# A change to a kernel

A Trainium2 kernel in raw Bass. Each change is traced through the code before it is run; then its result is given, and at the end why.

## The inputs

From the reference program:

~~~python
D_MODEL = 1024
BATCH = 1
SEQ = 2048
DEPTH = 2
DEC_BATCH = 8
DEC_SEQ = 4
PAST_LEN = 1024
PAGE_SIZE = 128
N_A_LAYERS = DEPTH // 2
N_B_LAYERS = DEPTH - N_A_LAYERS
D_A = 2 * D_MODEL
POOL_WINDOWS = (2, 4, 8, 16)
N_POOL_GROUPS = len(POOL_WINDOWS)
G_A = D_A // N_POOL_GROUPS
POOL_BUF = max(POOL_WINDOWS) - 1
N_HEADS = 8
HEAD_DIM = D_MODEL // N_HEADS // 2
KD = 2 * HEAD_DIM
VD = 2 * HEAD_DIM
D_B = N_HEADS * VD
Q_BLOCK = 128
SCALE = HEAD_DIM ** -0.5
EPS = 1e-6
kernel_name = 'yoco_pool_diffattn_decode_step'
_drawn_inputs = setup_inputs
def setup_inputs(seed: int = 0) -> dict:
    key = jax.random.key(seed)
    ks = jax.random.split(key, 32)
    n_pages = PAST_LEN // PAGE_SIZE
    n_used = DEC_BATCH * n_pages
    n_pool = (n_used * 5) // 4
    nrm = jax.random.normal
    f32 = jnp.float32
    page_table = jax.random.permutation(ks[0], n_pool)[:n_used].astype(jnp.int32).reshape(DEC_BATCH, n_pages)
    return {
        'x_prompt': nrm(ks[1], (BATCH, SEQ, D_MODEL), f32),
        'x_sample': nrm(ks[2], (DEC_BATCH, DEC_SEQ, D_MODEL), f32),
        'cache_k': nrm(ks[3], (n_pool, PAGE_SIZE, N_HEADS, KD), f32),
        'cache_v': nrm(ks[4], (n_pool, PAGE_SIZE, N_HEADS, VD), f32),
        'state_pool': nrm(ks[5], (N_A_LAYERS, DEC_BATCH, POOL_BUF, D_A), f32),
        'page_table': page_table,
        'norm_a_g': 1.0 + 0.02 * nrm(ks[6], (N_A_LAYERS, D_MODEL), f32),
        'w_in_a': nrm(ks[7], (N_A_LAYERS, D_MODEL, 2 * D_A), f32) * D_MODEL ** -0.5,
        'w_map_a': nrm(ks[8], (N_A_LAYERS, N_POOL_GROUPS, G_A, G_A), f32) * G_A ** -0.5,
        'scale_a': 1.0 + 0.02 * nrm(ks[9], (N_A_LAYERS, D_A), f32),
        'w_out_a': nrm(ks[10], (N_A_LAYERS, D_A, D_MODEL), f32) * D_A ** -0.5,
        'norm_kv_g': 1.0 + 0.02 * nrm(ks[11], (D_MODEL,), f32),
        'w_kv': nrm(ks[12], (D_MODEL, N_HEADS * (KD + VD)), f32) * D_MODEL ** -0.5,
        'norm_b_g': 1.0 + 0.02 * nrm(ks[13], (N_B_LAYERS, D_MODEL), f32),
        'w_in_b': nrm(ks[14], (N_B_LAYERS, D_MODEL, 2 * D_B), f32) * D_MODEL ** -0.5,
        'lambda_q1': 0.1 * nrm(ks[15], (N_B_LAYERS, HEAD_DIM), f32),
        'lambda_k1': 0.1 * nrm(ks[16], (N_B_LAYERS, HEAD_DIM), f32),
        'lambda_q2': 0.1 * nrm(ks[17], (N_B_LAYERS, HEAD_DIM), f32),
        'lambda_k2': 0.1 * nrm(ks[18], (N_B_LAYERS, HEAD_DIM), f32),
        'subln_g': 1.0 + 0.02 * nrm(ks[19], (N_B_LAYERS, VD), f32),
        'w_out_b': nrm(ks[20], (N_B_LAYERS, D_B, D_MODEL), f32) * D_B ** -0.5,
        'norm_f_g': 1.0 + 0.02 * nrm(ks[21], (D_MODEL,), f32),
    }
def setup_inputs(seed=0):
    import zlib
    import numpy as np
    out = dict(_drawn_inputs(seed))
    spreads = {}
    factors = {'norm_a_g': 2.753,
     'scale_a': 5.222,
     'norm_kv_g': 2.834,
     'norm_b_g': 5.712,
     'lambda_q1': 2.794,
     'lambda_k1': 3.835,
     'lambda_q2': 2.983,
     'lambda_k2': 6.024,
     'subln_g': 8.0,
     'norm_f_g': 2.721}
    for name, (base, spread) in spreads.items():
        noise = np.random.default_rng([zlib.crc32(name.encode()), seed]).standard_normal(out[name].shape)
        drawn = base * np.exp(spread * noise) if base else spread * noise
        out[name] = __import__('jax').numpy.asarray(drawn.astype(out[name].dtype))
    for name, factor in factors.items():
        out[name] = (out[name] * factor).astype(out[name].dtype)
    return out
~~~

## The kernel

This version passes the check below. Parts that the changes do not touch are left out, as marked.

~~~python
import math
from contextlib import ExitStack
import numpy as np
import concourse.bass as bass
from concourse import mybir
ALU = mybir.AluOpType
ACT = mybir.ActivationFunctionType
F32 = mybir.dt.float32
F32R = mybir.dt.float32r
I32 = mybir.dt.int32
AX_X = mybir.AxisListType.X
ds = bass.ds
P = 128
EPS = 1e-6
class Chain:
    def __init__(self, engine, sem, base, steps=None):
        self.engine, self.sem, self.base, self.n, self.steps = engine, sem, base, 0, steps
    def done(self, instruction):
# ... lines 19 to 27 left out
class Memory:
    def __init__(self, nc, ctx, part):
        self.nc, self.ctx, self.part, self.sems, self.held = nc, ctx, part, [], ExitStack()
    def sb(self, name, shape, dt=F32):
        return self.ctx.enter_context(self.nc.sbuf_tensor(f"{self.part}_{name}", shape, dt))
    def ps(self, name, shape, dt=F32):
        return self.ctx.enter_context(self.nc.psum_tensor(f"{self.part}_{name}", shape, dt))
    def sem(self, name):
        s = self.held.enter_context(self.nc.semaphore(f"{self.part}_{name}"))
        self.sems.append(s)
        return s
    def block(self):
        return self.ctx.enter_context(self.nc.Block())
    def clear(self, engine, part=slice(None)):
        for s in self.sems[part]:
            engine.sem_clear(s)
    def clear_all(self):
        with self.nc.Block() as block:
            @block.gpsimd
            def _(pool):
                self.clear(pool, slice(0, None, 5))
            @block.scalar
            def _(act):
                self.clear(act, slice(1, None, 5))
            @block.vector
            def _(dve):
                self.clear(dve, slice(2, None, 5))
            @block.tensor
            def _(pe):
                self.clear(pe, slice(3, None, 5))
            @block.sync
            def _(sp):
                self.clear(sp, slice(4, None, 5))
# ... lines 61 to 69 left out
class Norm:
    def __init__(self, m, blocks, ident, place, slots, junk, small, banks, gain, width, first_in=None, joined=None, ready=False):
        self.ready = ready
        self.joined, self.joined_in = joined, m.sem("norm_joined_in") if joined else None
        self.blocks, self.ident, self.place, self.slots, self.junk = blocks, ident, place, slots, junk
        self.banks, self.gain, self.width = banks, gain, width
# ... lines 76 to 82 stand in the diff
    def slot(self, b):
        return self.slots[b % len(self.slots)]
    def load(self, sp, b):
        src, n = self.blocks[b]
        ring = len(self.slots)
        if b >= ring:
            sp.wait_ge(self.turned, 2 * (b - ring + 1))
        if b == 0 and self.joined:
            row, more = self.joined
            sp.dma_start(self.slot(b)[row:n, :], more).then_inc(self.joined_in, 16)
            n = row
        sp.dma_start(self.slot(b)[0:n, :], src).then_inc(self.x_in[b % ring], 16)
        if b == 0 and self.gain:
            sp.dma_start(self.gain[0], self.gain[1].partition_broadcast(P)).then_inc(self.gain_in, 16)
    def square(self, act, b):
        if b == 0 and self.ready:
            act.sem_inc(self.summed, 1)
            return
        n = self.blocks[b][1]
        ring = len(self.slots)
        act.wait_ge(self.x_in[b % ring], 16 * (b // ring) + 16)
# ... lines 104 to 110 left out
    def root(self, act, b):
        if b == 0 and self.ready:
            act.sem_inc(self.rooted, 1)
# ... lines 114 to 120 left out
    def clear(self, dve):
        dve.memset(self.ss[:, :], 0.0).then_inc(self.cleared, 1)
    def average(self, dve, b):
        if b == 0 and self.ready:
            dve.sem_inc(self.averaged, 1)
# ... lines 126 to 131 left out
    def apply(self, dve, b):
        if b == 0 and self.ready:
            dve.sem_inc(self.inverted, 1)
            dve.sem_inc(self.scaled, 1)
# ... lines 136 to 172 left out
    def low(self, dve, b):
# ... lines 174 to 185 left out
class PoolLayer:
    def __init__(self, nc, ctx, D, K, even, parts, blocks, block_at):
        self.nc, self.ctx, self.D, self.K, self.parts = nc, ctx, D, K, parts
        m = self.m = Memory(nc, ctx, "pool")
        self.KC = KC = D["w_in_a"].shape[1] // P
        NG = D["w_map_a"].shape[1]
# ... lines 192 to 206 left out
        HD = D["lambda_q1"].shape[1]
# ... lines 208 to 213 left out
        R, S = parts[-1][2], D["x_prompt"].shape[1]
        self.blocks = [(blocks[-1][0], 2 * R), *blocks]
        self.block_at = [(-1, 0), *block_at]
        self.turn_banks = []
        self.norm = Norm(m, self.blocks, K["ident"], self.place, banks=self.turn_banks, slots=rows,
                         junk=m.sb("junk", [P, KC * P]), small=m.sb("stats", [P, -(-4 * len(self.blocks) // P) * P]),
                         gain=(gain[:, :], D["norm_a_g"][0]), width=KC * P, joined=(R, D["x_prompt"][0, S - R:S, :]))
    def place(self, b):
# ... lines 222 to 225 left out
    def load_w(self, sp, kind, q):
        g = q % self.NG
        src = self.columns(self.D["w_mix"], g * self.GA) if kind == "u" else self.columns(
            self.D["w_in_a"][0], self.DA + g * self.GA)
        sp.dma_start(self.wst[kind][:, :, :], src).then_inc(self.w_in_sem[kind], 16)
    def raw(self, g):
        return self.wst["uz"[g % 2]]
    def load_raw(self, sp, g, ks=slice(None)):
        first = g == 0 and ks.start == 0
        src = self.columns(self.D["w_in_a"][0], g * self.GA)
        sp.dma_start(self.raw(g)[:, ks, :], src[:, ks, :]).then_inc(self.raw_in[self.NG if first else g], 16)
    def load_map(self, sp, g):
        src = self.D["w_map_a"][0][g:g + 1].rearrange("o (k p) n -> p (o k) n", p=P)
        sp.dma_start(self.wmap[g % 2][:, :, :], src).then_inc(self.map_in[g % 2], 16)
    def run(self, nxt):
        nc, D, K, parts = self.nc, self.D, self.K, self.parts
        m, norm = self.m, self.norm
        KC, DA, NG, GA, GC = self.KC, self.DA, self.NG, self.GA, self.GC
        PN = len(parts)
        R = parts[-1][2]
# ... lines 246 to 254 left out
        NBLK = len(self.blocks)
# ... lines 256 to 412 left out
        def _(pool):
            ident, win = K["ident"], K["win"]
            pool.memset(ident[:, :], 0.0).then_inc(ident_made, 1)
# ... lines 416 to 429 left out
        def _(act):
# ... lines 431 to 480 left out
            def take(n):
# ... lines 482 to 485 left out
                if kind == "z":
                    if k >= 2:
                        act.wait_ge(taken_dve, k - 1)
                    N, NCH, CW = chunks(kind, p)
# ... lines 490 to 498 left out
                before = K["zeros"] if p == 0 else K["carry"][(p - 1) % 2]
# ... lines 500 to 541 left out
        def _(dve):
# ... lines 543 to 611 left out
            def gate(n):
                p, g, q, i, kind, j = at(n)
                k = q * GC + j
                N = parts[p][1]
# ... lines 616 to 642 left out
            def norm_step(b, step):
# ... lines 644 to 649 left out
                elif step == 2 and b == 0:
                    for i in range(2):
                        dve.wait_ge(norm.hi, i + 1)
                        dve.sem_inc(norm.lo, 1)
# ... lines 654 to 682 left out
        def _(pe):
# ... lines 684 to 704 left out
            def rows_step(g, k):
# ... lines 706 to 724 left out
                if k == 4:
# ... lines 726 to 728 left out
                    pe.transpose(ut_bank, urow[:, 0:P], K["ident"][:, :]).then_inc(u_turned, 1)
# ... lines 730 to 738 left out
                if k == 7:
                    pe.wait_ge(m_copied, g + 1)
                    pe.transpose(ut_bank, mrow[:, :], K["ident"][:, :]).then_inc(m_turned, 1)
# ... lines 742 to 752 left out
            for n in range(NT):
# ... lines 754 to 763 left out
                _, NCH, CW = chunks(kind, p)
# ... lines 765 to 774 left out
class OutLayer:
    def __init__(self, nc, ctx, D, full, rest, rows_x, early):
        self.nc, self.ctx, self.D, self.full, self.rest, self.rows_x = nc, ctx, D, full, rest, rows_x
        w = D["w_out_a"][0]
        self.KC, self.N = w.shape[0] // P, w.shape[1]
# ... lines 780 to 784 left out
        self.gst = [early[:, g0 + i * n:g0 + (i + 1) * n].rearrange("p (k n) -> p k n", k=self.KC) for i in range(2)]
# ... lines 786 to 797 left out
    def run(self, nxt, before):
        nc, D, m = self.nc, self.D, self.m
        full, rest, rows_x, KC, N, LK = self.full, self.rest, self.rows_x, self.KC, self.N, self.LK
        wst, gst, w_sem, g_sem, load_g = self.wst, self.gst, self.w_sem, self.g_sem, self.load_g
# ... lines 802 to 807 stand in the diff
        acc = [m.ps(f"acc{i}", [P, N]) for i in range(2)]
        gs = m.sb("g_sample", [P, KC, rest])
        xr = m.sb("x_sample", [P, QN])
        sample_acc = m.ps("sample_acc", [P, QN])
        x_sem, out_sem = ([m.sem(f"{n}{i}") for i in range(2)] for n in ("x_in", "out"))
        row, row_stats, junk = nxt.slots[0], m.sb("row_stats", [P, 4]), self.gst[0][:, :, :].rearrange("p k n -> p (k n)")
# ... lines 814 to 825 left out
        def _(sp):
# ... lines 827 to 854 left out
            nxt.load_w(sp, 0)
            step(0, 1, True, True)
            sp.wait_ge(sample_added, 1)
            for j in range(CG):
                sp.dma_start(D["x1"][full * P:full * P + rest, j * QN:(j + 1) * QN], xr[j * rest:(j + 1) * rest, :]
# ... lines 860 to 862 left out
                step(i, 1, True, True)
            step(pairs - 2, 0, False, True)
# ... lines 865 to 874 stand in the diff
                act.wait_ge(g_sem[s], 16 * i + 16)
                if not (isinstance(i, int) and i == 0):
# ... lines 877 to 890 left out
            act.wait_ge(nxt.row_sem, 16)
            act.wait_ge(g_lo, full)
            act.activation(junk[:, 0:N], row[:, :], ACT.Square, accum_out=row_stats[:, 0:1]).then_inc(row_squared, 1)
# ... lines 894 to 896 left out
        def _(dve):
# ... lines 898 to 927 left out
            dve.tensor_scalar(row_stats[:, 1:2], row_stats[:, 0:1], 1.0 / N, EPS, ALU.mult, ALU.add).then_inc(row_mean, 1)
# ... lines 929 to 973 left out
class Project:
    def __init__(self, nc, ctx, D, K, early, slot, parts, blocks, block_at, gains):
        self.nc, self.ctx, self.D, self.K, self.parts, self.blocks, self.block_at = nc, ctx, D, K, parts, blocks, block_at
        self.gains = gains
        m = self.m = Memory(nc, ctx, "proj")
        self.KC = D["w_kv"].shape[0] // P
# ... lines 980 to 983 left out
        n = self.KC * self.CN
# ... lines 985 to 991 stand in the diff
        src = kd[1].rearrange("(k p) n -> p k n", p=P)[:, :, c0:c0 + self.CN]
        sp.dma_start(self.wst[w % 2][:, :, :], src).then_inc(self.w_sem[w % 2], 16)
    def place(self, b):
        p, col = self.block_at[b]
        return (*self.x[p % 2], col) if col < self.CN else (*self.rest, 0)
    def run(self, even, nxt, before):
        nc, D, K, m, parts, blocks, KC, CN = self.nc, self.D, self.K, self.m, self.parts, self.blocks, self.KC, self.CN
        units, gains, wst, w_sem = self.units, self.gains, self.wst, self.w_sem
        CT = CN // P
        PN, NUN = len(parts), len(units)
        R = parts[-1][2]
# ... lines 1003 to 1008 left out
        NBLK = len(blocks)
        odd = [m.sb(f"odd_x_{n}", [P, KC, CN], F32R) for n in ("hi", "lo")]
# ... lines 1011 to 1017 stand in the diff
        acc = [m.ps(f"acc{i}", [P, CN]) for i in range(NS)]
        self.turn_banks += [m.ps(f"turn{i}", [P, KC // 2, P]) for i in range(2)]
        key_bank = m.ps("turn_keys", [P, CT, P])
# ... lines 1021 to 1028 stand in the diff
            m.sem(n) for n in ("hi", "lo", "mm", "taken_act", "taken_dve", "k_turned", "t_hi", "t_lo", "x_sample_made"))
        block = m.block()
        first_block = [min(b for b, (q, _) in enumerate(self.block_at) if q == p) for p in range(PN)] + [NBLK]
# ... lines 1032 to 1045 left out
        for n in range(len(steps)):
# ... lines 1047 to 1049 left out
            plan.append((stores[s], last_k[s]))
# ... lines 1051 to 1061 left out
        def wait_taken(eng, n):
            if kind(n) == "z":
                eng.wait_ge(taken_act, by_act[n + 1])
            else:
# ... lines 1066 to 1076 stand in the diff
        def norm_block(p, u):
            if p + 1 == PN or not 1 <= u <= first_block[p + 2] - first_block[p + 1]:
# ... lines 1079 to 1081 left out
        def _(sp):
            def store_turned(n):
# ... lines 1084 to 1087 left out
                for part, t in (("hi", th), ("lo", tl)):
                    dst = D[f"{name}T_{part}"]
# ... lines 1090 to 1095 left out
            def store_rows(n):
# ... lines 1097 to 1107 left out
                if name in "kv":
                    dst = D[name + "_prompt"][r0:r0 + rn, cols]
# ... lines 1110 to 1118 stand in the diff
                if b == 0 and w + 2 < NWU:
                    sp.wait_ge(lo, (w + 1) * KC)
# ... lines 1121 to 1123 left out
                if b == 0:
                    c = norm_block(p, u + 1)
                    if c is not None:
                        norm.load(sp, c)
                if p == PN - 1 and u == NUN // 2 + 1 and b == 0:
                    done = max(d for x, d in t_index.items() if steps[x][0] < p or steps[x][1] < NUN // 2)
                    for s in range(NR):
                        sp.wait_ge(t_out[s], 32 * len(range(s, done + 1, NR)))
                    sp.wait_ge(mm, step_at[PN - 1, 0, order[PN - 1][0]])
                    sp.wait_ge(norm.turned, 2 * NBLK)
                    nxt.first_loads(sp)
                if transposed(n):
                    store_turned(n)
                else:
                    store_rows(n)
# ... lines 1139 to 1148 stand in the diff
            stored, last = plan[n]
            if stored:
# ... lines 1151 to 1158 left out
        def _(act):
# ... lines 1160 to 1182 left out
            split(0, range(KC // 2, KC))
            norm.high(act, 1)
# ... lines 1185 to 1190 stand in the diff
                    split(w + 1, PIECES[b])
                if kind(n) == "z":
# ... lines 1193 to 1207 left out
        def _(dve):
# ... lines 1209 to 1219 left out
            def turned_low(n):
# ... lines 1221 to 1225 left out
                if transposed(n):
                    dve.wait_ge(t_lo, d + 1)
                    dve.sem_inc(taken_dve, 1)
            norm.clear(dve)
            norm.scale(dve, 0)
            norm.scale(dve, 1)
            norm.low(dve, 0)
            split(0, range(0, KC // 2))
            norm.scale(dve, 2)
            split(0, range(KC // 2, KC))
            norm.low(dve, 1)
# ... lines 1237 to 1242 stand in the diff
                    split(w + 1, PIECES[b])
                if transposed(n):
                    turned_low(n)
                elif kind(n) != "z":
# ... lines 1247 to 1255 left out
                if c is not None and b == 3:
                    norm.low(dve, c)
                    if c == NBLK - 1:
# ... lines 1259 to 1317 left out
QUAD = 4
class FirstHead:
# ... lines 1320 to 1326 stand in the diff
        self.kk = tile[:, 0:2 * S].rearrange("p (c s) -> p c s", c=2)
        self.qx = tile[:, 2 * S:4 * S].rearrange("p (c s) -> p c s", c=2)
        self.sem = self.m.sem("in")
    def first_loads(self, sp):
        HD = self.HD
        for name, dst, top, bottom in (("kT", self.kk, "hi", "lo"), ("qT", self.qx, "lo", "hi")):
            for part, rows in ((top, slice(0, HD)), (bottom, slice(HD, P))):
# ... lines 1334 to 1340 stand in the diff
        pool.iota(self.dist, [[1, S]], base=P - S, channel_multiplier=-1).then_inc(made, 1)
        pool.wait_ge(made, 1)
# ... lines 1343 to 1346 left out
class FirstPages:
    def __init__(self, nc, ctx, D, S, R, H, kp, vp):
        self.D, self.S, self.R, self.H = D, S, R, H
        NB, self.NPG = D["page_table"].shape
        m = self.m = Memory(nc, ctx, "pages")
        self.kp, self.vp = (t[:, :].rearrange("p (g n) -> p g n", g=self.NPG) for t in (kp, vp))
        self.table = m.sb("table", [1, NB * self.NPG], I32)
        self.qrow, self.krow = m.sb("q_rows", [R, H * P]), m.sb("k_rows", [R, H * P])
        self.tab_in, self.row_in = m.sem("tab_in"), m.sem("row_in")
        self.k_in, self.v_in = ([m.sem(f"{n}_in{i}") for i in range(self.NPG)] for n in "kv")
        self.V_FIRST = self.NPG // 2
    def first_rows(self, sp):
        sp.dma_start(self.table[:, :], self.D["page_table"].rearrange("(o b) g -> o (b g)", o=1)).then_inc(self.tab_in, 16)
        sp.dma_start(self.qrow[:, :], self.D["q_rows"][self.S:self.S + self.R, :]).then_inc(self.row_in, 16)
        sp.dma_start(self.krow[:, :], self.D["k_sample"]).then_inc(self.row_in, 16)
    def load(self, sp, name, b, g):
        cache, dst, sem = {"k": (self.D["cache_k"], self.kp, self.k_in), "v": (self.D["cache_v"], self.vp, self.v_in)}[name]
        n = sp.value_load(self.table[0:1, ds(b * self.NPG + g, 1)], min_val=0, max_val=cache.shape[0] - 1)
        sp.dma_start(dst[:, g, :], cache[ds(n, 1), :, :, :].rearrange("o p h d -> (o p) (h d)")).then_inc(sem[g], 16)
def attention(nc, D, K, S, H, head0, early, slot, nxt, before):
    NB = S // P
    HD = K["HD"]
# ... lines 1369 to 1373 left out
    NX, NG = 6, 5
    NSC, NAT = 3, 4
# ... lines 1376 to 1388 left out
    def group(u, g):
        j, far = blocks_of(u)
        near = -(-(j + 1) // QUAD)
        r, g = (0, g) if g < near else (1, g - near)
# ... lines 1393 to 1398 left out
    with ExitStack() as ctx:
        m = Memory(nc, ctx, "attn")
        m.sems.append(head0.sem)
        kk = [head0.kk, m.sb("k_hi_lo", [P, 2, S], F32R)]
        qx = [head0.qx, m.sb("q_lo_hi", [P, 2, S], F32R)]
# ... lines 1404 to 1420 stand in the diff
        (scored, reduced, expd, combined, turned, taken, applied, o_done, seq, bias_ok, passed, pool_passed) = (
            m.sem(n) for n in ("scored", "reduced", "expd", "combined", "turned", "taken", "applied", "o_done", "seq",
# ... lines 1423 to 1425 left out
        def _(sp):
            KINDS = (("kT", kk, "hi", "lo"), ("qT", qx, "lo", "hi"), ("qT", qs, "hi", "lo"))
            def load_kq(h, n, cols, sem):
                name, dst, top, bottom = KINDS[n // 2]
                part, rows = ((top, slice(0, HD)), (bottom, slice(HD, P)))[n % 2]
                src = D[f"{name}_{part}"][h * P:(h + 1) * P, cols].rearrange("(c p) s -> p c s", c=2)
                sp.dma_start(f32(dst[h % 2][rows, :, cols]), src).then_inc(sem, 16)
            def load_v(h):
                src = D["v_prompt"][:, h * P:(h + 1) * P].rearrange("(b p) n -> p b n", p=P)
                sp.dma_start(v[h % 2][:, :, :], src).then_inc(v_sem[h % 2], 16)
            def store(u):
                h = u // NP
                for r in range(2):
                    qb = blocks_of(u)[r]
                    sp.wait_ge(o_done, 2 * u + r + 1)
                    sp.dma_start(D["o_rows"][qb * P:(qb + 1) * P, h * P:(h + 1) * P], ost[u % 2][:, r, :]
# ... lines 1442 to 1447 stand in the diff
            load_v(1)
            nxt.first_rows(sp)
            for u in range(NU):
                store(u)
                h, n = divmod(u + 1, NP)
                if 1 <= h < H - 1:
                    if n == 0:
                        sp.wait_ge(scored, h * NP * NX)
                    if n < 6:
                        load_kq(h + 1, n, slice(0, S), kq_in[(h + 1) % 2])
                    elif n == 6:
                        sp.wait_ge(applied, h * NP * NG)
                        load_v(h + 1)
                elif h == H - 1:
                    if n == 0:
                        sp.wait_ge(nxt.tab_in, 16)
                        sp.wait_ge(scored, h * NP * NX)
                    if n < nxt.NPG // 2:
                        nxt.load(sp, "k", 0, 2 * n)
                        nxt.load(sp, "k", 0, 2 * n + 1)
                    elif n == nxt.NPG // 2:
                        sp.wait_ge(applied, h * NP * NG)
                        sp.wait_ge(reduced, h * NP * NX)
                        sp.wait_ge(bias_ok, H)
                        for g in range(nxt.V_FIRST):
                            nxt.load(sp, "v", 0, g)
            for s in out_sem:
                sp.wait_ge(s, 16 * NU)
# ... lines 1476 to 1482 stand in the diff
                    pool.wait_ge(reduced, h * NP * NX)
                pool.sem_inc(pool_passed, 1)
                pool.tensor_scalar(bias[(h + 1) % 2][:, :], bias[h % 2][:, :], 2.0 ** (-8.0 / H), None, ALU.mult
                                   ).then_inc(bias_ok, 1)
        @block.tensor
        def _(pe):
            def score(u, x):
# ... lines 1490 to 1494 left out
                qb = blocks_of(u)[r]
# ... lines 1496 to 1502 stand in the diff
                if idx >= 2:
# ... lines 1504 to 1510 stand in the diff
                    pe.matmul(out[:, o:o + w], qx[a][:, c, q], keys, start=True, stop=False)
                    last = pe.matmul(out[:, o:o + w], q_again, keys, start=False, stop=True)
                last.then_inc(scored, 1)
            def turn(u, g):
# ... lines 1515 to 1522 left out
                for kb in kbs:
                    last = pe.transpose(t_ps[idx % 2][:, kb % QUAD, :], sc[u % NSC][:, 0, a0 + kb * P:a0 + (kb + 1) * P],
                                        K["ident"][:, :])
# ... lines 1526 to 1558 left out
        def _(act):
            def exp(u, i):
                if not 0 <= u < NU:
                    return
                s, r, c = u % NSC, i // 2, i % 2
                x = i + 2 * r
                act.wait_ge(reduced, u * NX + x + 1)
                part = sc[s][:, c, span(u, r)]
                act.activation(part, part, ACT.Exp, scale=-1.0, bias=low[s][:, x:x + 1],
                               accum_out=sums[s][:, i:i + 1]).then_inc(expd, 1)
            def take(u, g):
                if not 0 <= u < NU:
# ... lines 1571 to 1576 stand in the diff
                act.activation(at[idx % NAT][:, 0:n, :], t_ps[idx % 2][:, 0:n, :], ACT.Copy).then_inc(taken, 1)
            def result(u, r):
# ... lines 1579 to 1583 left out
                act.activation(ost[u % 2][:, r, :], o_ps[r], ACT.Copy, scale=inv[u % NSC][:, 2 * r:2 * r + 1]).then_inc(o_done, 1)
# ... lines 1585 to 1597 left out
        def _(dve):
            def reduce(u, x):
                if u >= NU:
                    return
                s, h = u % NSC, u // NP
                r, c, k0, n = chunk(u, x)
                qb = blocks_of(u)[r]
                idx = u * NX + x
                if x == 0 and u >= NSC:
# ... lines 1607 to 1612 stand in the diff
                a0 = span(u, r).start + k0
                dve.wait_ge(scored, idx + 1)
                dve.sem_inc(passed, 1)
                dve.tensor_tensor_reduce(sc[s][:, c, a0:a0 + n], s_ps[idx % 2][:, 0:n], bias[h % 2][:, b0:b0 + n], -SCALE,
                                         low[s][:, x - 2:x - 1] if x >= 4 else -BIG, ALU.add, ALU.min,
                                         low[s][:, x:x + 1]).then_inc(reduced, 1)
            def combine(u, r):
                if not 0 <= u < NU:
                    return
                s = u % NSC
                dve.wait_ge(expd, 4 * u + 2 * r + 2)
                if u >= NSC:
                    dve.wait_ge(o_done, 2 * (u - NSC) + r + 1)
                pair = slice(2 * r, 2 * r + 2)
                dve.reciprocal(inv[s][:, pair], sums[s][:, pair]).then_inc(seq, 1)
# ... lines 1628 to 1632 left out
                part = span(u, r)
                dve.scalar_tensor_tensor(out=sc[s][:, 0, part], in0=sc[s][:, 1, part], scalar=coef[s][:, r:r + 1],
                                         in1=sc[s][:, 0, part], op0=ALU.mult, op1=ALU.add).then_inc(combined, 1)
# ... lines 1636 to 1645 left out
def sample_attention(nc, D, K, S, H, NB, TS, first_pages, last, before):
    HD = K["HD"]
    R = NB * TS
# ... lines 1649 to 1651 left out
    ROWS = P
# ... lines 1653 to 1655 left out
    NPG, PG = D["page_table"].shape[1], D["cache_k"].shape[1]
# ... lines 1657 to 1661 left out
    NG = NPG // GP
    HH = H // 2
    with ExitStack() as ctx:
        m = Memory(nc, ctx, "smp")
        qrow, krow, kp, vp = first_pages.qrow, first_pages.krow, first_pages.kp, first_pages.vp
        row_in, k_in, v_in = first_pages.row_in, first_pages.k_in, first_pages.v_in
# ... lines 1668 to 1675 left out
        low = m.sb("lowest", [ROWS, NG + 1])
        ssum, rsum, coef, lamc, tcol, scol, ccol = (
# ... lines 1678 to 1703 left out
        def _(sp):
# ... lines 1705 to 1720 left out
            def sample_stored():
                sp.wait_ge(o_out, 16 * H * NB)
# ... lines 1723 to 1731 left out
        def _(pool):
# ... lines 1733 to 1750 left out
            def store(b):
# ... lines 1752 to 1756 left out
                pool.wait_ge(o_out, 16 * H * (b + 1))
                pool.sem_inc(o_stored, 1)
# ... lines 1759 to 1761 left out
            pool.sem_inc(o_stored, FREE)
# ... lines 1763 to 1771 left out
        def _(dve):
            CONSTS = 6 + PAIR + 2
            c = Chain(dve, seq, 0, CONSTS)
            ident = K["ident"]
            dve.sem_inc(taken[1], FREE)
            dve.sem_inc(reduced, FREE)
# ... lines 1778 to 1798 left out
            def diagonal(b, first):
# ... lines 1800 to 1804 left out
                for comp in range(2):
                    part = slice(comp * HD, (comp + 1) * HD)
                    for i in range(PAIR):
                        at = i * SLOT + comp * TS
                        dve.tensor_copy(qd[part, i * CG:(i + 1) * CG, at:at + TS],
                                        qT[part, i * CG:(i + 1) * CG, ds(b * TS, TS)]).then_inc(q_ready, 1)
                dve.tensor_copy(know[:, :, :], kn[:, :, ds(b * TS, TS)]).then_inc(q_ready, 1)
            def pages(b, gs):
# ... lines 1813 to 1820 left out
            def reduce(b, place):
                ps = n_ps if place == NG else s_ps[place][:, :]
                cols = slice(PAST, KEYS) if place == NG else slice(place * GP * P, (place + 1) * GP * P)
                if place:
                    dve.wait_ge(reduced, FREE + b * (NG + 1) + place)
                dve.wait_ge(scored, b * (NG + 1) + place + 1)
                dve.sem_inc(passed, 1)
                dve.tensor_tensor_reduce(pr[:, cols], ps, bias[:, cols], -SCALE, low[:, place - 1:place] if place else -BIG,
                                         ALU.add, ALU.min, low[:, place:place + 1]).then_inc(reduced, 1)
            def weigh(b):
# ... lines 1831 to 1834 left out
                dve.tensor_tensor(coef[:, :], rsum[:, :], lamc[:, :], ALU.mult).then_inc(seq, 1)
                dve.wait_ge(seq, k + 2)
                dve.tensor_scalar(mc[:, :], sel[:, :], coef[:, 0:1], None, ALU.mult).then_inc(mixed, 1)
# ... lines 1838 to 1882 left out
        def _(act):
            act.sem_inc(taken[0], FREE)
            def pages(b, first, gs=range(NPG)):
# ... lines 1886 to 1932 left out
        def _(pe):
            ident = K["ident"]
            pe.sem_inc(o_taken, FREE)
            pe.wait_ge(row_in, 32)
            for j in range(4):
                src = qrow if j < 2 else krow
# ... lines 1939 to 2026 left out
class LastLayer:
    def __init__(self, nc, ctx, D, K, full, rest, H, w_hi, squares):
        self.D, self.K, self.full, self.rest, self.H = D, K, full, rest, H
        w = D["w_out_b"][0]
        self.KC, self.N = KC, N = w.shape[0] // P, w.shape[1]
# ... lines 2032 to 2042 left out
        self.o, self.z, self.x1 = ([m.sb(f"{n}{i}", [P, N]) for i in range(2)] for n in ("o", "z", "x1"))
# ... lines 2044 to 2057 left out
    def load_oz(self, sp, b, s, n=P):
        for src, t in ((self.D["o_rows"], self.o), (self.D["z_rows"], self.z)):
            sp.dma_start(t[s][0:n, :], src[ds(b * P, n), :]).then_inc(self.oz_sem[s], 16)
    def load_x1(self, sp, b, s, n=P):
        sp.dma_start(self.x1[s][0:n, :], self.D["x1"][ds(b * P, n), :]).then_inc(self.x_sem[s], 16)
# ... lines 2063 to 2083 left out
    def sync(self, sp, sample_stored):
# ... lines 2085 to 2088 left out
        def store(b, s, n=P):
            sp.wait_ge(self.done, b + 1)
# ... lines 2091 to 2141 left out
    def post_act(self, act, b, s, n=P):
        act.wait_ge(self.added, b + 1)
        act.activation(self.sq[s][0:n, :], self.x1[s][0:n, :], ACT.Square, accum_out=self.ys[s][0:n, :]).then_inc(self.y_sq, 1)
# ... lines 2145 to 2169 left out
    def post_dve(self, dve, b, s, n=P):
        x1 = self.x1[s]
        dve.wait_ge(self.mm, b + 1)
        dve.wait_ge(self.x_sem[s], 8 * (b - s) + 16)
        dve.tensor_tensor(x1[0:n, :], self.acc[s][0:n, :], x1[0:n, :], ALU.add).then_inc(self.added, 1)
        dve.wait_ge(self.y_sq, b + 1)
        dve.tensor_scalar(self.ys[s][0:n, :], self.ys[s][0:n, :], 1.0 / self.N, EPS, ALU.mult, ALU.add).then_inc(self.y_mean, 1)
# ... lines 2177 to 2184 left out
        dve.scalar_tensor_tensor(out=self.y[s][0:n, :], in0=x1[0:n, :], scalar=self.yq[s][0:n, 0:1], in1=self.gf[0:n, :],
                                 op0=ALU.mult, op1=ALU.mult).then_inc(self.done, 1)
# ... lines 2187 to 2205 left out
def program(nc, D):
    S, DM = D["x_prompt"].shape[1:]
    NB, TS = D["x_sample"].shape[:2]
    R = NB * TS
# ... lines 2210 to 2212 left out
    KC = DM // P
    D["gatedT"] = nc.dram_tensor("gatedT", (DA, NT), F32, kind="Internal").ap()
    D["w_mix"] = nc.dram_tensor("w_mix", (DM, DA), F32, kind="Internal").ap()
    for n in ("x1", "q_rows", "z_rows", "o_rows"):
        D[n] = nc.dram_tensor(n, (NT, DM), F32, kind="Internal").ap()
    for n in ("kT_hi", "kT_lo", "qT_hi", "qT_lo"):
        D[n] = nc.dram_tensor(n, (DM, S), F32, kind="Internal").ap()
# ... lines 2220 to 2225 left out
    with ExitStack() as ctx:
        m = Memory(nc, ctx, "all")
        K = {"ident": m.sb("ident", [P, P]), "neglam": m.sb("neg_lambda", [P, 1]), "gain_v": m.sb("gain_v", [P, 1]),
             "gain_kv": m.sb("gain_kv", [P, KC]), "gain_b": m.sb("gain_b", [P, KC])}
        PARTS = 4
        part = S // PARTS
        parts = [(p * part, part + (R if p == PARTS - 1 else 0), R if p == PARTS - 1 else 0) for p in range(PARTS)]
        blocks = [(D["x_prompt"][0, b * P:(b + 1) * P, :], P) for b in range(S // P)] + [(x_sample, R)]
# ... lines 2234 to 2236 left out
        H = D["cache_k"].shape[2]
        K["HD"] = D["lambda_q1"].shape[1]
        size = 2 * KC * part
        halves = lambda t: [t[:, i * KC * part:(i + 1) * KC * part].rearrange("p (k t) -> p k t", k=KC) for i in range(2)]
        with ExitStack() as below:
            even = Memory(nc, below, "even").sb("x", [P, size], F32R)
        with ExitStack() as back:
            r = Memory(nc, back, "region")
            early = r.sb("early", [P, size])
            with ExitStack() as front:
# ... lines 2247 to 2253 left out
                layer = PoolLayer(nc, front, D, K, halves(even), parts, blocks, block_at)
                layer.run(out)
            with ExitStack() as below:
                queries = Memory(nc, below, "first").sb("queries", [P, KC * P], F32R)
            slot = r.sb("slot", [P, KC * P])
            with ExitStack() as below:
                kq0 = Memory(nc, below, "first").sb("kq", [P, 4 * S], F32R)
            with ExitStack() as below:
                w_hi = Memory(nc, below, "last").sb("w_hi", [P, KC, D["w_out_b"].shape[2]], F32R)
            with ExitStack() as middle:
                proj = Project(nc, middle, D, K, early, slot, parts, x1_blocks, block_at, gains)
                head0 = FirstHead(nc, back, D, K, S, kq0, queries, early)
                with ExitStack() as inner:
                    out.ctx, out.m.ctx = inner, inner
# ... lines 2268 to 2278 stand in the diff
                    end = sample_attention(nc, D, K, S, H, NB, TS, pages, final, done)
                    end.clear_all()
                    for used in (done, end, head0.m, pages.m, final.m):
# ... lines 2282 to 2285 left out
def kernel(**inputs):
    import concourse.bacc as bacc
    from concourse.bass_utils import run_bass_kernel_spmd as run
    nc = bacc.Bacc("TRN2", target_bir_lowering=False, num_devices=1)
    arrays, D = {}, {}
# ... lines 2291 to 2293 left out
        D[name] = nc.dram_tensor(f"in_{name}", a.shape, mybir.dt.from_np(a.dtype), kind="ExternalInput").ap()
    (B, S, DM), (DB, TS, _) = inputs["x_prompt"].shape, inputs["x_sample"].shape
    _, page, H, KD = inputs["cache_k"].shape
# ... lines 2297 to 2304 left out
    for name, shape in outs.items():
        D[name] = nc.dram_tensor(f"out_{name}", shape, F32, kind="ExternalOutput").ap()
# ... lines 2307 to 2309 left out
~~~

## The check

Each version is built for the chip and then run in the instruction-level simulator with its race detector on. The run must end, and the outputs must be finite and agree with the reference within bounds. A version can fail by a data race, a semaphore race, a deadlock, NaN or inf, wrong values, a read of memory that it has not written, or a refusal by the build. The simulator fills memory that was never written with NaN and refuses most reads of bytes that still belong to an earlier tile.

## Change 1, to the kernel above

~~~diff
--- before.py
+++ after.py
@@ -76,7 +76,7 @@
         NB, ring = len(blocks), len(slots)
         self.half = width // P // 2
         self.ss, self.mean, self.rt, self.rstd = (small[:, i * NB:(i + 1) * NB] for i in range(4))
-        self.x_in = [first_in if i == 0 and first_in else m.sem(f"norm_x_in{i}") for i in range(ring)]
+        self.x_in = [first_in[i] if first_in and i < len(first_in) else m.sem(f"norm_x_in{i}") for i in range(ring)]
         (self.gain_in, self.cleared, self.summed, self.averaged, self.rooted, self.inverted, self.scaled, self.turned,
          self.hi, self.lo) = (m.sem("norm_" + n) for n in (
              "gain_in", "cleared", "summed", "averaged", "rooted", "inverted", "scaled", "turned", "hi", "lo"))
@@ -802,6 +802,9 @@
         CG = 4
         QN = N // CG
         wh, wl = m.sb("w_hi", [P, KC, N], F32R), m.sb("w_lo", [P, KC, N], F32R)
+        with ExitStack() as below:
+            next_row = Memory(nc, below, "proj").sb("next_row", [P, N])
+            nxt.slots.append(next_row)
         gh = [m.sb(f"g_hi{i}", [P, KC, P], F32R) for i in range(2)]
         gl = [m.sb(f"g_lo{i}", [P, KC, P], F32R) for i in range(2)]
         xs = [m.sb(f"x{i}", [P, N]) for i in range(2)]
@@ -865,10 +868,13 @@
             step(pairs - 2, 1, False, True)
             sp.dma_start(nxt.slots[0][:, :], D["x1"][0:P, :]).then_inc(nxt.row_sem, 16)
             step(pairs - 1, 0, False, False)
+            sp.dma_start(next_row[:, :], D["x1"][P:2 * P, :]).then_inc(nxt.next_sem, 16)
             step(pairs - 1, 1, False, False)
+        def finish(sp):
             for s in range(2):
                 sp.wait_ge(out_sem[s], 16 * pairs)
             sp.wait_ge(sample_out, 16 * CG)
+        self.finish = finish
         @block.scalar
         def _(act):
             def split(i, s, first=0):
@@ -985,7 +991,7 @@
         self.wst = [early[:, i * n:(i + 1) * n].rearrange("p (k n) -> p k n", k=self.KC) for i in range(2)]
         self.w_sem = [m.sem(f"w_in{i}") for i in range(2)]
         self.slots, self.x, self.turn_banks = [slot], [], []
-        self.row_sem = m.sem("row_in")
+        self.row_sem, self.next_sem = m.sem("row_in"), m.sem("next_row_in")
     def load_w(self, sp, w):
         i, kd = self.units[w % len(self.units)]
         c0 = kd[2] * self.W + i * self.CN
@@ -1011,7 +1017,9 @@
         self.x += [even, odd]
         wh = [m.sb(f"w_hi{i}", [P, KC, CN], F32R) for i in range(2)]
         wl = [m.sb(f"w_lo{i}", [P, KC, CN], F32R) for i in range(2)]
-        self.slots += [m.sb(f"x{i}", [P, KC * P]) for i in range(2)]
+        m.sb("next_row_room", [P, KC * P])
+        self.slots.append(m.sb("x", [P, KC * P]))
+        junk = m.sb("junk", [P, KC * P])
         res = [m.sb(f"res{i}", [P, CN]) for i in range(NS)]
         th = [m.sb(f"turned_hi{i}", [P, CN], F32R) for i in range(NR)]
         tl = [m.sb(f"turned_lo{i}", [P, CN], F32R) for i in range(NR)]
@@ -1021,8 +1029,8 @@
         xs = m.sb("x_sample", [P, len(gains), KC, R])
         self.rest = [m.sb(f"rest_x_{n}", [P, KC, R], F32R) for n in ("hi", "lo")]
         assert R * CT == P
-        norm = Norm(m, blocks, K["ident"], self.place, self.slots, m.sb("junk", [P, KC * P]),
-                    m.sb("stats", [P, 4 * NBLK]), self.turn_banks, None, KC * P, self.row_sem, ready=True)
+        m.sb("room", [P, KC * P // 2])
+        norm = Norm(m, blocks, K["ident"], self.place, self.slots, junk, m.sb("stats", [P, 4 * NBLK]), self.turn_banks, None, KC * P, [self.row_sem, self.next_sem], ready=True)
         out_sem = [m.sem(f"out{i}") for i in range(NS)]
         t_out = [m.sem(f"turned_out{i}") for i in range(NR)]
         hi, lo, mm, taken_act, taken_dve, k_turned, t_hi, t_lo, xs_made = (
@@ -1066,11 +1074,12 @@
                 eng.wait_ge(taken_dve, by_dve[n + 1])
         def tokens(p, b):
             return parts[p][0] + b * P, (P if b < CT else R)
-        bias_made = m.sem("bias_made")
+        bias_made, rows_stored = m.sem("bias_made"), m.sem("rows_stored")
         assert NWU % 2 == 0
         @block.gpsimd
         def _(pool):
-            before.clear(pool)
+            pool.wait_ge(rows_stored, 1)
+            before.m.clear(pool)
             pool.wait_ge(lo, (NWU - 1) * KC)
             pool.wait_ge(mm, step_at[PN - 1, NUN - 2, CT] + 1)
             nxt.first_bias(pool, bias_made)
@@ -1110,9 +1119,10 @@
                 else:
                     dst = D[name + "_rows"][r0:r0 + rn, cols]
                 sp.dma_start(dst, res[n % NS][:, :]).then_inc(out_sem[n % NS], 16)
-            norm.load(sp, 1)
             norm.load(sp, 2)
             self.load_w(sp, 1)
+            before.finish(sp)
+            sp.sem_inc(rows_stored, 1)
             norm.load(sp, 3)
             for n, (p, u, b) in enumerate(steps):
                 w = p * NUN + u
@@ -1139,10 +1149,12 @@
                 late = late_keys(n)
                 if late is not None:
                     store_turned(late)
+        def finish(sp):
             for s in range(NS):
                 sp.wait_ge(out_sem[s], 16 * stores[s])
             for s in range(NR):
                 sp.wait_ge(t_out[s], 32 * len(range(s, len(t_index), NR)))
+        self.finish = finish
         def take(eng, n):
             p, u, b = steps[n]
             eng.wait_ge(mm, n + 1)
@@ -1185,6 +1197,7 @@
             norm.moments(act, 3)
             norm.high(act, 2)
             norm.high(act, 3)
+            act.wait_ge(rows_stored, 1)
             for n, (p, u, b) in enumerate(steps):
                 w = p * NUN + u
                 if b < CT:
@@ -1237,6 +1250,7 @@
             norm.scale(dve, 3)
             norm.low(dve, 2)
             norm.low(dve, 3)
+            dve.wait_ge(rows_stored, 1)
             for n, (p, u, b) in enumerate(steps):
                 w = p * NUN + u
                 if b < CT:
@@ -1320,7 +1334,7 @@
     def __init__(self, nc, ctx, D, K, S, tile, queries, early):
         self.D, self.S, self.HD, self.H = D, S, K["HD"], D["cache_k"].shape[2]
         self.near = S // P // 2 - 1
-        self.first_q = queries[:, 0:4 * P].rearrange("p (c s) -> p c s", c=2)
+        self.first_q = queries[:, 0:8 * P].rearrange("p (c s) -> p c s", c=2)
         self.dist, self.bias = early[:, 0:S].bitcast(I32), early[:, S:2 * S]
         self.SCALE = float(self.HD) ** -0.5
         self.m = Memory(nc, ctx, "head0")
@@ -1334,7 +1348,7 @@
                 src = self.D[f"{name}_{part}"][0:P, :].rearrange("(c p) s -> p c s", c=2)
                 sp.dma_start(f32(dst[rows, :, :]), src).then_inc(self.sem, 16)
         for part, rows in (("hi", slice(0, HD)), ("lo", slice(HD, P))):
-            src = self.D[f"qT_{part}"][0:P, self.near * P:(self.near + 2) * P].rearrange("(c p) s -> p c s", c=2)
+            src = self.D[f"qT_{part}"][0:P, (self.near - 1) * P:(self.near + 3) * P].rearrange("(c p) s -> p c s", c=2)
             sp.dma_start(f32(self.first_q[rows, :, :]), src).then_inc(self.sem, 16)
     def first_bias(self, pool, made):
         S, slope = self.S, 2.0 ** (-8.0 / self.H)
@@ -1404,17 +1418,18 @@
         qs = [m.sb(f"q_hi_lo{i}", [P, 2, S], F32R) for i in range(2)]
         v = [early[:, 2 * i * S:(2 * i + 1) * S].rearrange("p (b n) -> p b n", n=VD) for i in range(2)]
         bias = [early[:, (2 * i + 1) * S:(2 * i + 2) * S] for i in range(2)]
+        low = [m.sb(f"lowest{i}", [P, NX]) for i in range(NSC)]
+        sums = [m.sb(f"sums{i}", [P, 4]) for i in range(NSC)]
+        inv = [m.sb(f"inv{i}", [P, 4]) for i in range(NSC)]
+        coef = [m.sb(f"coef{i}", [P, 2]) for i in range(NSC)]
         sc = [m.sb(f"scores{i}", [P, 2, (NB + 1) * P]) for i in range(NSC)]
         at = [slot[:, i * QUAD * P:(i + 1) * QUAD * P].rearrange("p (b n) -> p b n", n=P) for i in range(2)]
         at += [m.sb(f"aT{i}", [P, QUAD, P]) for i in range(2, NAT)]
         ost = [m.sb(f"o_st{i}", [P, 2, VD]) for i in range(2)]
-        low = [m.sb(f"lowest{i}", [P, NX]) for i in range(NSC)]
-        sums = [m.sb(f"sums{i}", [P, 4]) for i in range(NSC)]
-        inv = [m.sb(f"inv{i}", [P, 4]) for i in range(NSC)]
-        coef = [m.sb(f"coef{i}", [P, 2]) for i in range(NSC)]
         s_ps = [m.ps(f"s{i}", [P, CH]) for i in range(2)]
         t_ps = [m.ps(f"t{i}", [P, QUAD, P]) for i in range(2)]
         o_ps = [m.ps(f"o{i}", [P, QUAD * P])[:, 0:VD] for i in range(2)]
+        heads_stored = m.sem("heads_stored")
         kq_in = [m.sem(f"kq_in{i}") for i in range(2)]
         v_sem = [m.sem(f"v_in{i}") for i in range(2)]
         out_sem = [m.sem(f"o_out{i}") for i in range(2)]
@@ -1442,6 +1457,8 @@
                                  ).then_inc(out_sem[u % 2], 16)
             for n in (4, 5):
                 load_kq(0, n, slice(0, S), kq_in[0])
+            before.finish(sp)
+            sp.sem_inc(heads_stored, 1)
             load_v(0)
             for n in range(6):
                 load_kq(1, n, slice(0, S), kq_in[1])
@@ -1476,7 +1493,8 @@
         @block.gpsimd
         def _(pool):
             pool.sem_inc(bias_ok, 1)
-            before.clear(pool)
+            pool.wait_ge(heads_stored, 1)
+            before.m.clear(pool)
             for h in range(H - 1):
                 pool.wait_ge(bias_ok, h + 1)
                 if h:
@@ -1496,7 +1514,7 @@
                 idx = u * NX + x
                 if u == 0 and x == 0:
                     pe.wait_ge(head0.sem, 96)
-                elif u == 1 and x == 0:
+                elif u == 2 and x == 0:
                     pe.wait_ge(kq_in[0], FIRST_KQ)
                 elif u % NP == 0 and x == 0:
                     pe.wait_ge(kq_in[a], 96 * (h // 2) + (96 if a else FIRST_KQ))
@@ -1504,7 +1522,7 @@
                     pe.wait_ge(reduced, idx - 1)
                 out = s_ps[idx % 2]
                 q = slice(qb * P, (qb + 1) * P)
-                q_again = qs[a][:, c, q] if u else head0.first_q[:, c, (qb - head0.near) * P:(qb - head0.near + 1) * P]
+                q_again = qs[a][:, c, q] if u >= 2 else head0.first_q[:, c, (qb - head0.near + 1) * P:(qb - head0.near + 2) * P]
                 for o in range(0, n, 512):
                     w = min(512, n - o)
                     keys = kk[a][:, c, k0 + o:k0 + o + w]
@@ -1571,6 +1589,8 @@
                     return
                 n = len(group(u, g)[1])
                 idx = u * NG + g
+                if u == 0 and g == 0:
+                    act.wait_ge(heads_stored, 1)
                 act.wait_ge(turned, idx + 1)
                 if idx >= NAT:
                     act.wait_ge(applied, idx + 1 - NAT)
@@ -1607,6 +1627,8 @@
                     dve.wait_ge(turned, (u - NSC + 1) * NG)
                 if x == 0 and u % NP == 0:
                     dve.wait_ge(bias_ok, h + 1)
+                if u == 1 and x == 0:
+                    dve.wait_ge(heads_stored, 1)
                 if x >= 4:
                     dve.wait_ge(reduced, idx - 1)
                 b0 = S - (qb + 1) * P + k0
@@ -2268,11 +2290,11 @@
                     out.run(proj, layer.m)
                 layer.m.held.close()
                 even2 = Memory(nc, middle, "even2").sb("x", [P, size], F32R)
-                proj.run(halves(even2), head0, out.m)
+                proj.run(halves(even2), head0, out)
                 out.m.held.close()
             with ExitStack() as hold:
                 pages = FirstPages(nc, hold, D, S, R, H, Memory(nc, hold, "hold").sb("kq", [P, 4 * S]), early)
-                done = attention(nc, D, K, S, H, head0, early, slot, pages, proj.m)
+                done = attention(nc, D, K, S, H, head0, early, slot, pages, proj)
                 proj.m.held.close()
                 with ExitStack() as above:
                     final = LastLayer(nc, above, D, K, S // P, R, H, w_hi, slot)
~~~

### Trace

1. The hunks in order.
- Norm: `first_in` becomes a list of semaphores for ring slots 0 and 1.
- OutLayer: `next_row` is allocated and released between `w_lo` and `g_hi0`, and appended to `nxt.slots`.
- Out SP: a load of x1 rows P:2P with `next_sem`; the final waits move to `finish`.
- Project: `next_sem`, `next_row_room`, one `x`, `junk` moved up, 2 KiB `room`.
- Project engines: pool clears after `rows_stored`; SP drops `norm.load(sp, 1)`, calls `before.finish`, increments; ACT and DVE wait before the step loop; the closing waits move to `finish`.
- FirstHead: `first_q` grows from two query blocks to four.
- Attention: the small tiles go before `sc`; `heads_stored` added; SP finishes proj's stores after two `qs` loads; pool, ACT `take(0,0)` and DVE `reduce(1,0)` wait; `qs` is first used at u=2.
- Calls pass `out` and `proj` instead of their memories.

2. Where is `next_row`? Offsets are from the end of `slot`. Out's `w_hi` and `w_lo` take 16*1024*4 = 65536 B each, so `next_row` is 131072..135168, the lower half of `g_hi0` (131072..139264). In proj: `even2` 32768, `odd` 2*16384, `wh` 32768, `wl` 32768, total 131072. `next_row_room` then covers exactly `next_row`, so no proj tile shares its bytes.

3. Does the early load overwrite a live `g_hi0`? It follows `step(pairs - 1, 0, False, False)`. With pairs=8 this is block 14, the last user of s=0. The body of `step` is left out; if it stores block 14's result it has waited for that sum, whose matmuls read `g_hi0`. Block 15 uses `g_hi1`. The DRAM source, block 1's rows, was stored from `xs[1]`, a tile reused by blocks 3, 5 and so on, so its store must have been awaited long before. Nothing printed contradicts this.

4. Slots and semaphores. `self.slots` is [slot, next_row, x], ring 3. Block 1 waits `x_in[1] >= 16*(1//3)+16 = 16` on `next_sem`, supplied by the out DMA. Block 4 brings it to 32 after `turned >= 4`. Block 2 uses `x`; block 3 uses slot 0 after `turned >= 2`. `next_sem` belongs to proj's memory, so clearing out's semaphores leaves it alone.

5. Which proj writes precede `rows_stored`, while out's stores may still read SBUF? Out's tiles: `g_hi`/`g_lo` end at 163840, `xs` 163840..172032, `gs` to 174080, `xr` to 175104. Proj's early writes: `next_row` 131072..135168 (scaled in place), `x` 135168..139264, `junk` 139264..143360, even x below 32768, `wh`/`wl` below 131072, `load_w(1)` into `early`, and `stats`, which `norm.clear` sets first. Is `stats` clear of `xs`? NS and NR are left out. PSUM admits NS=5 with two turn banks and `key_bank`. With NS=5, NR=3, `res` and turned tiles take 10240+12288 from 143360 to 165888; sample x 2048, `rest` 2048, `room` 2048 put `stats` at 172032, exactly where `gs` starts. `gs` is no store source. The 2 KiB `room` fits that count; other constants could land it in `xs`, which the page cannot settle.

6. `res`, `th`, `tl` and sample x may lie over `xs`. They are written in the step loop, and ACT and DVE both pass `wait_ge(rows_stored, 1)` before it; the later norm blocks come there too.

7. Can proj deadlock? SP issues `norm.load(2)`, `load_w(1)`, waits only for DMAs already issued, then increments and loads block 3. ACT and DVE need block 3 before their own wait, and `norm.load(3)` needs only `turned >= 2`, from work before it. There is no cycle.

8. Clears. Pool waits for `rows_stored`, incremented after SP's last wait on out's `out_sem` and `sample_out`. Other engines left out's block earlier. In attention `heads_stored` plays that part for proj's semaphores, and `proj.m.held.close()` still comes after attention is built.

9. Space: proj grows by 2 KiB `room`; the counts of step 5 end at 172304, below out's 175104 from the same base, and out's peak is unchanged because `next_row` is released before `g_hi0`. Attention only reorders.

10. Which attention writes precede `heads_stored`? `hold` 32768, table 256, q and k rows 8192 give 41216; `kk1`, `qx1`, `qs0`, `qs1` reach 106752; the small tiles 192 B raw, up to 384 padded. `sc0` ends by 124544 and `sc1` by 141952. Proj's `res` starts at 143360. At u=0 DVE writes `sc0` and small tiles, ACT `exp` the same: clear. `sc2` crosses `res`, but `reduce(1,0)` already waits. `aT2`, `aT3` and `ost` lie higher and follow `take(0,0)`, which waits; SP's page rows and head 1 loads follow `finish`.

11. The two `qs0` loads precede `finish`. They write 73984..90368, proj's `wh`, which no DMA store reads. Their DRAM source is head 0's qT rows, the same that `first_loads` read after waiting `t_out` for every earlier part and the first half of the last one. Those stores were complete on SP's own path.

12. `first_q`: near = 16/2-1 = 7. The load covers blocks 6..9, 512 columns times c=2 = 1024, all of `queries`. At u=0, blocks 7 and 8 index 1 and 2; at u=1, blocks 6 and 9 (if pairs move outward; `blocks_of` is left out) index 0 and 3. The store parts 1 and 2 were finished. The load overwrites norm slot 0, guarded by `norm.turned, 2 * NBLK`. The total of 96 on `head0.sem` stays, with six loads.

13. `queries` shares its bytes with `slot`, hence with `at[0]` and `at[1]`. Can `take(0,0)` write while a score of u=1 reads `first_q`? `take` waits `turned >= 1`, so the question is whether PE issues `turn(0,0)` after all u=1 scores. That loop is left out. Three score slots and `reduce(u)` waiting for `turned` of u-3 fit a pipeline with turns two pairs behind scores, where `score(1,5)` precedes `turn(0,0)`. PE matmuls complete in program order, as the Trainium skill's TensorE page states, so the increment would cover those reads. A lag of one with interleaving would race; this is the main open risk.

14. Attention waits: SP's finish depends only on issued DMAs, PE at u=2 waits for `FIRST_KQ`, issued before it. DVE at u=1 and ACT at `take(0,0)` are released by one increment. No cycle appears.

15. Weighing: no certain fault is met. The riskiest access is the wider `first_q` over `at`, closed by `act.wait_ge(turned, idx + 1)` if turns lag by two pairs; next is the position of `stats`. The forecast is a pass, with a data race as the alternative.

Verdict before the run: it passes the check (chance of passing: 74 in 100).

### Result

The version passed the check. It also gave the right result on a Trainium2 chip.

## Why change 1 passed

A near version failed with a data race:

~~~text
RaceCondition: Single-core race (core 0)
WRITE(attn_lowest0) without proper synchronization with prior op READ(proj_turned_lo2) that updates proj_turned_out2 to 672, but this WRITE only waited on proj_turned_out2 >= 640. The prior op is SDMA packets on HWDGE queue of SP (qSPDynamicHW) engines 0,1,2,3,4,5,6,7,8,9,10,11,12,13,14,15 (#564 on engine 0).
Prior Instruction I-9824 :  SP DMACopy out=[dt.float32@qT_lo_set+1574400:[[2048, 128], [1, 512]]] in=[dt.float32@proj_turned_lo2_set:[[512, 128], [1, 512]]] queue=qSPDynamicHW mode=Copy oob_is_err=True cce_op=AluOpType.bypass single_packet=False ant_dge_precooked=True  update:S[proj_turned_out2]+=16
[cut]
~~~

From that version to this one:

~~~diff
--- before.py
+++ after.py
@@ -1419,12 +1419,12 @@
         v = [early[:, 2 * i * S:(2 * i + 1) * S].rearrange("p (b n) -> p b n", n=VD) for i in range(2)]
         bias = [early[:, (2 * i + 1) * S:(2 * i + 2) * S] for i in range(2)]
+        low = [m.sb(f"lowest{i}", [P, NX]) for i in range(NSC)]
+        sums = [m.sb(f"sums{i}", [P, 4]) for i in range(NSC)]
+        inv = [m.sb(f"inv{i}", [P, 4]) for i in range(NSC)]
+        coef = [m.sb(f"coef{i}", [P, 2]) for i in range(NSC)]
         sc = [m.sb(f"scores{i}", [P, 2, (NB + 1) * P]) for i in range(NSC)]
         at = [slot[:, i * QUAD * P:(i + 1) * QUAD * P].rearrange("p (b n) -> p b n", n=P) for i in range(2)]
         at += [m.sb(f"aT{i}", [P, QUAD, P]) for i in range(2, NAT)]
         ost = [m.sb(f"o_st{i}", [P, 2, VD]) for i in range(2)]
-        low = [m.sb(f"lowest{i}", [P, NX]) for i in range(NSC)]
-        sums = [m.sb(f"sums{i}", [P, 4]) for i in range(NSC)]
-        inv = [m.sb(f"inv{i}", [P, 4]) for i in range(NSC)]
-        coef = [m.sb(f"coef{i}", [P, 2]) for i in range(NSC)]
         s_ps = [m.ps(f"s{i}", [P, CH]) for i in range(2)]
         t_ps = [m.ps(f"t{i}", [P, QUAD, P]) for i in range(2)]
~~~

The easiest place to break is the start of attention. Proj's closing store waits no longer end its own block but run as `before.finish(sp)` inside attention's block, so DVE and ACT work on pair 0 while proj's last stores may still read SBUF. At u=0 nothing on DVE waits for `heads_stored`; `reduce` writes `low[0]` as soon as the first score is done. So every tile touched before that wait must avoid proj's store sources.

The moved `low`, `sums`, `inv` and `coef` lines do this. Counted from the end of `slot`, `qs` ends at 106752, so the small tiles take 106752..107136 (32 B each), over proj's `wl` (98304..131072), which no DMA store reads. `sc[1]` then ends at 141952, below `res` at 143360.

In the near version they follow `ost`: three `sc` of 17408 B, two `aT` of 2048 B and two `ost` of 1024 B bring `lowest0` to 165120. With five `res` and three turned pairs, `proj_turned_lo2` is 163840..165888. The message names that pair: the write had waited only for `proj_turned_out2 >= 640`, while the store's read completes at 672. The rule, from the code and the message, is that a write over a DMA's source must be ordered after that DMA's read, and a wait for its full increment does that. `sc[2]`, `aT` and `ost` also lie over store sources but come after the `heads_stored` waits.

The trace in hindsight. The forecast was right. Step 10 decided it: it placed the small tiles from 106752, ended `sc1` at 141952 against `res` at 143360, and gave the waits that cover `sc2`, `aT2`, `aT3` and `ost`. 

Step 5 guessed NS=5 and NR=3; the names `proj_turned_lo2` and `lowest0` in the message fit that count, so `stats` at 172032 starts where `xs` ends. Step 3 rested on the left-out body of `step`, and step 12 on `blocks_of`. Step 13 rested on the left-out PE loop and called it the main risk; the passing run shows no race there in the simulator, though the loop itself remains unseen.

To carry over. When the final store waits of one phase move into the next phase, lay out both phases in bytes and check that every tile written before the moved wait, even a 24-byte statistic, misses every source of a store still in flight.
